# A change to a kernel

A Trainium2 kernel in raw Bass. Each change is traced through the code before it is run; then its result is given, and at the end why.

## The inputs

From the reference program:

~~~python
D_MODEL = 1024
BATCH = 1
SEQ = 1024
DEPTH = 1
DEC_BATCH = 1
DEC_SEQ = 64
PAST_LEN = 512
CHUNK = 64
N_META = 16
HEAD_DIM = 64
R_HEADS = 8
R_WIDTH = R_HEADS * HEAD_DIM
DECAY_LORA = 64
AAA_LORA = 64
GATE_LORA = 128
R_COLS = 3 * R_WIDTH + DECAY_LORA + AAA_LORA + GATE_LORA
LNX_EPS = 64e-5
A_HEADS = 8
A_KV_HEADS = 2
A_GROUP = A_HEADS // A_KV_HEADS
A_WIDTH = A_HEADS * HEAD_DIM
A_KV_WIDTH = A_KV_HEADS * HEAD_DIM
WINDOW = 128
WIN_CHUNKS = WINDOW // CHUNK
SCALE = HEAD_DIM ** -0.5
N_BUCKETS = 32
MAX_DISTANCE = 128
MIX_WIDTH = R_WIDTH + A_WIDTH
IN_COLS = R_COLS + A_WIDTH + 2 * A_KV_WIDTH
D_FF = 4 * D_MODEL
NORM_EPS = 1e-6
NEG = -1e30
kernel_name = 'hymba_rwkv7_swa_sink_stream_step'
~~~

The reference program's inputs, by name, type and shape:

~~~text
x_prompt: float32 [1, 1024, 1024]
x_sample: float32 [1, 64, 1024]
state_wkv: float32 [1, 1, 8, 64, 64]
state_shift: float32 [1, 1, 1, 1792]
cache_win_k: float32 [1, 1, 128, 2, 64]
cache_win_v: float32 [1, 1, 128, 2, 64]
cache_meta_k: float32 [1, 1, 16, 2, 64]
cache_meta_v: float32 [1, 1, 16, 2, 64]
meta_tokens: float32 [16, 1024]
rel_bias: float32 [32, 8]
norm1: float32 [1, 1024]
w_in: float32 [1, 1024, 2560]
mu_shift: float32 [1, 1792]
w0: float32 [1, 512]
w2: float32 [1, 64, 512]
a0: float32 [1, 512]
a2: float32 [1, 64, 512]
g2: float32 [1, 128, 512]
k_k: float32 [1, 512]
k_a: float32 [1, 512]
r_k: float32 [1, 8, 64]
lnx_w: float32 [1, 512]
lnx_b: float32 [1, 512]
q_norm: float32 [1, 64]
k_norm: float32 [1, 64]
attn_sink: float32 [1, 8]
attn_out_norm: float32 [1, 512]
w_out: float32 [1, 1024, 1024]
norm2: float32 [1, 1024]
w_up: float32 [1, 1024, 4096]
w_down: float32 [1, 4096, 1024]
~~~

## The kernel

This version passes the check below. Parts that the changes do not touch are left out, as marked.

~~~python
from contextlib import ExitStack
import numpy as np
import concourse.bass as bass
from concourse import mybir
F32 = mybir.dt.float32
F32R = mybir.dt.float32r
ALU = mybir.AluOpType
ACT = mybir.ActivationFunctionType
AX_X = mybir.AxisListType.X
P = 128
D_MODEL, SEQ, N_META, DEC_SEQ = 1024, 1024, 16, 64
CHUNK, HD = 64, 64
PAD = 48
T = PAD + N_META + SEQ + DEC_SEQ
NT = T // P
S0 = T - DEC_SEQ
KT = D_MODEL // P
RT = 14
QT = 4
NU = 20
K_AT, V_AT = 18, 19
GROUPS = [(PAD, 384 - PAD), (384, 384), (768, 384)]
# ... lines 23 to 27 left out
NEG = -1e30
ROWS = dict(shift=(0, 14), mu=(14, 14), w0=(28, 4), a0=(32, 4), kk=(36, 4), ka=(40, 4), rk=(44, 4), lnw=(48, 4),
            lnb=(52, 4), n1=(56, 8), n2=(64, 8), an=(72, 4), qn=(76, 1), kn=(77, 1))
NROW = 78
class Count:
    def __init__(self, sem, per=1):
        self.sem, self.per = sem, per
    def n(self, step, k=0):
        return step * self.per + (k + 1)
def build_program(nc, i, o, stop=99):
    with ExitStack() as whole:
        used = []
        def sem(name, per=1):
            used.append(nc.alloc_semaphore(name))
            return Count(used[-1], per)
# ... lines 43 to 47 left out
        def sb(name, shape, dt=F32, ctx=whole, side="left"):
            return ctx.enter_context(nc.sbuf_tensor(name, shape, dt, side=side))
        ident = sb("ident", [P, P])
        ones = sb("ones", [P, P])
        ones_bd = sb("ones_bd", [P, P])
        par = sb("par", [P, NROW])
        eps = sb("eps", [P, 4])
        last_p = sb("last_p", [P, 2, RT])
        w_stage = sb("w_stage", [P, 2, KT, P])
# ... lines 57 to 71 stand in the diff
def three_pass(pe, out, hi, lo, x_hi, x_lo, first, last):
    pe.matmul(out, hi, x_hi, start=first, stop=False)
    pe.matmul(out, hi, x_lo, start=False, stop=False)
    return pe.matmul(out, lo, x_hi, start=False, stop=last)
def phase_project(nc, i, o, s):
    sem, sb, proj, ident, ones_bd, par, eps = (s[k] for k in "sem sb proj ident ones_bd par eps".split())
    w_stage, bank, col, last_p = (s[k] for k in "w_stage bank col last_p".split())
    with ExitStack() as ctx:
        w_hi = sb("w_hi", [P, 2, KT, P], F32R, ctx)
        w_lo = sb("w_lo", [P, 2, KT, P], F32R, ctx)
# ... lines 82 to 95 stand in the diff
        x_turned, x_gained = sem("x_turned"), sem("x_gained", 2)
        xhi_ok, xlo_ok = sem("xhi_ok"), sem("xlo_ok")
        w_in_sem = [sem("w_loaded0"), sem("w_loaded1")]
        whi_ok, wlo_ok = sem("whi_ok"), sem("wlo_ok")
        acc_full, acc_read = sem("acc_full", 3), sem("acc_read", 3)
# ... lines 101 to 145 stand in the diff
                        sp.wait_ge(whi_ok.sem, whi_ok.n(pos - 2))
                        sp.wait_ge(wlo_ok.sem, wlo_ok.n(pos - 2))
                    if halves:
                        for h in range(2):
                            sp.dma_start(w_stage[:, slot, :, 64 * h:64 * h + 64],
                                         w_cols[:, :, c0 + 256 * h:c0 + 256 * h + 64]).then_inc(w_in_sem[slot].sem, 16)
                    else:
# ... lines 153 to 210 stand in the diff
                def evac(pos, slot, u):
                    for g, (c, n) in enumerate(GROUPS):
                        act.wait_ge(acc_full.sem, acc_full.n(pos, g))
# ... lines 214 to 292 stand in the diff
                        dve.wait_ge(acc_full.sem, acc_full.n(pos - 2, 2))
                    dve.tensor_tensor(w_lo[:, slot], w_stage[:, slot], w_hi[:, slot].bitcast(F32), ALU.subtract).then_inc(wlo_ok.sem, 1)
                def mix(pos, u):
                    dve.wait_ge(acc_read.sem, acc_read.n(pos, 2))
                    pu = proj[:, u] if isinstance(u, int) else proj[:, bass.ds(u, 1)].rearrange("p a n -> p (a n)")
# ... lines 298 to 371 stand in the diff
    with ExitStack() as ctx:
        def buf(name, shape):
# ... lines 374 to 380 stand in the diff
        Z2, L2 = buf("Z2", [P, 2, 512]), buf("L2", [P, 2, 512])
        enL, SQ, KE, BB = buf("enL", [P, 512]), buf("SQ", [P, 512]), buf("KE", [P, 512]), buf("BB", [P, 512])
        elc = buf("elc", [P, 8])
        AZ, btok, ktok, vtok = buf("AZ", [P, 8, P]), buf("btok", [P, 512]), buf("ktok", [P, 512]), buf("vtok", [P, 512])
        Ab = w_stage[:].rearrange("p s k c -> p (s k c)").rearrange("p (h c) -> p h c", h=8)
        Ak = buf("Ak", [P, 8, 256])
        X, XT, Pm, Ml = buf("X", [P, 8, P]), buf("XT", [P, 8, P]), buf("Pm", [P, 8, P]), buf("Ml", [P, 8, P])
        WU = X
        Tr, Gm = buf("Tr", [P, 2, 4, 64]), ktok[:].rearrange("p (e a v) -> p e a v", e=2, a=4)
        Qm = btok[:].rearrange("p (a t) -> p a t", a=4)
        Ha, Hb, Hs, Hp = (buf(f"H{n}", [P, 4, 64]) for n in "absp")
        ys, yq = buf("ys", [P, 512]), buf("yq", [P, 512])
        qst, kst, vs = buf("qst", [P, 2, 4, 64]), buf("kst", [P, 2, 144]), buf("vs", [P, 192])
        vtk, vmt, vms = buf("vtk", [P, 2, P]), buf("vmt", [16, P]), buf("vms", [16, P])
# ... lines 395 to 450 stand in the diff
                for hl in range(2):
                    rows = slice(64 * hl, 64 * hl + 64)
                    dve.tensor_scalar(sink[rows], sink8[rows].rearrange("p (r x) -> p r x", x=2)[:, :, hl], -1.0, None, ALU.mult)
            @block.scalar
            def _(act):
                act.dma_start(st_in, i["wkv"].rearrange("h i j -> i h j")).then_inc(st_ok.sem, 16)
                act.dma_start(ck[0:16], i["cmk"]).then_inc(ck_in.sem, 16)
                act.dma_start(ck[16:80], i["ck"][64:128]).then_inc(ck_in.sem, 16)
# ... lines 459 to 466 stand in the diff
                    act.activation(dst[:, 0:P], bank[1 + b][:, 0:P], ACT.Copy)
                    act.activation(dst[0:64, P:2 * P], bank[1 + b][0:64, P:2 * P], ACT.Copy)
                    act.activation(dst[0:16, 2 * P:3 * P], bank[1 + b][0:16, 2 * P:3 * P], ACT.Copy).then_inc(kv_c.sem, 1)
                    act.wait_ge(kv_c.sem, kv_c.n(b))
                    for name, rows, c, lo in (("wk_p", P, 0, 0), ("wk_s", 64, 1, 64), ("mk_p", 16, 2, 0)):
                        if b:
                            name = name.replace("k", "v", 1)
                        act.dma_start(o[name].rearrange("a b t k d -> (a b t) (k d)")[lo:lo + rows],
                                      dst[0:rows, P * c:P * c + P]).then_inc(outs.sem, 16)
                act.activation(vmt[:], bank[2][0:16, 2 * P:3 * P], ACT.Copy)
# ... lines 477 to 487 stand in the diff
                    pe.transpose(bank[1 + b][0:16, 2 * P:3 * P], proj[:, u, PAD:64], ident[:]).then_inc(kv_t.sem, 1)
                pe.wait_ge(st_ok.sem, 16)
                pe.wait_ge(ck_in.sem, 32)
                for p in range(4):
                    pe.transpose(bank[3][:, 64 * p:64 * p + 64], st_in[:, P * p:P * p + P], ident[0:64, 0:64])
                pe.transpose(bank[4][:, 0:80], ck, ident[0:80, 0:80]).then_inc(st_t.sem, 1)
SCHEDULE = [("tr_a", 4), ("tr_b", 0), ("tr_k", 5), ("tr_v", 3),
# ... lines 495 to 516 left out
        self.at = {n: (b, sum(c == b for _, c in SCHEDULE[:k])) for k, (n, b) in enumerate(SCHEDULE)}
# ... lines 518 to 531 left out
def loop_heads(nc, i, o, s, v):
    sem, proj, ident, ones_bd, eps, bank, col = (s[k] for k in "sem proj ident ones_bd eps bank col".split())
    tri, lvl, reset, id2, w2, a2, g2, bias, sink = (v[k] for k in "tri lvl reset id2 w2 a2 g2 bias sink".split())
    AR, Bt, Kt, bh, kh, vst, Z2, L2, enL, SQ, KE, BB, elc = (v[k] for k in "AR Bt Kt bh kh vst Z2 L2 enL SQ KE BB elc".split())
    AZ, btok, ktok, vtok, Ab, Ak, X, XT, Pm, Ml, WU = (v[k] for k in "AZ btok ktok vtok Ab Ak X XT Pm Ml WU".split())
    Tr, Gm, Qm, Ha, Hb, Hs, Hp, ys, yq = (v[k] for k in "Tr Gm Qm Ha Hb Hs Hp ys yq".split())
    qst, kst, vs, vtk, vmt, vms, ksm, Lg, PT, PTm, nm, sm, sk = (
        v[k] for k in "qst kst vs vtk vmt vms ksm Lg PT PTm nm sm sk".split())
# ... lines 540 to 546 left out
    yq_ok, yrs, yn_ok, yg_ok, yb_ok = (sem(n) for n in "yq_ok yrs yn_ok yg_ok yb_ok".split())
    mx_ok, nm_ok, sk_ok, se_ok, pe_ok, den_ok, rec_ok, p_ok = (
        sem(n, 2) for n in "mx_ok nm_ok sk_ok se_ok pexp_ok den_ok rec_ok p_ok".split())
    hp_t, hp_c, done, cache_k, cache_v = (sem(n) for n in "hp_t hp_c wkv_out cache_k cache_v".split())
# ... lines 551 to 568 left out
    with nc.Block() as block:
        @block.tensor
        def _(pe):
# ... lines 572 to 590 left out
            def prep_kk(j):
# ... lines 592 to 594 left out
                pe.matmul(b[:], ones_bd[:], SQ[:], start=True, stop=True).then_inc(full("kk'"), 1)
# ... lines 596 to 1304 left out
    sb = s["sb"]
# ... lines 1306 to 1313 left out
            v[name] = s["sem"](f"h_{name}")
# ... lines 1315 to 1317 left out
    sem, proj, eps, bank, col, ones = (s[k] for k in "sem proj eps bank col ones".split())
    x_hi, x_lo = v["x_hi"], v["x_lo"]
    s["wo_in"] = [sem(f"wo_loaded{b}", 48) for b in range(2)]
    sq_ok, sum_ok, ln_ok, rs_ok, scaled, hi_ok, lo_ok = (
        sem(f"mix_{n}") for n in "sq sum ln rs scaled hi lo".split())
# ... lines 1323 to 1354 left out
                dve.scalar_tensor_tensor(out=tile(4 + t), in0=tile(4 + t), scalar=col("an", t), in1=proj[:, 8, PAD:T],
                                         op0=ALU.mult, op1=ALU.mult).then_inc(scaled.sem, 1)
# ... lines 1357 to 1366 left out
    w, c, slot = i["w_out"], slice(P * m, P * m + P), m % 2
    for rows, k, src in ((slice(0, P), slice(0, 4), w[0:512, c].rearrange("(k p) c -> p k c", p=P)),
                         (slice(0, 64), slice(4, 8), w[512:768, c].rearrange("(k p) c -> p k c", p=64)),
                         (slice(64, P), slice(4, 8), w[768:1024, c].rearrange("(k p) c -> p k c", p=64))):
        sp.dma_start(s["w_stage"][rows, slot, k, :], src).then_inc(s["wo_in"][slot].sem, 16)
# ... lines 1372 to 1379 left out
    pe.wait_ge(v["sq_ok"].sem, v["sq_ok"].n(k))
    if g == 2 and m == 0:
        pe.wait_ge(v["ln_ok"].sem, v["ln_ok"].n(0))
# ... lines 1383 to 1389 left out
        act.wait_ge(v["nrm_ok"].sem, v["nrm_ok"].n(KT * g - 1))
    act.activation(rs, s["bank"][6 + g % 2][:, 0:n], ACT.Ln, bias=s["eps"][:, 0:1], scale=1.0 / D_MODEL).then_inc(v["ln_ok"].sem, 1)
    act.wait_ge(v["ln_ok"].sem, v["ln_ok"].n(g))
    act.activation(rs, rs, ACT.Exp, scale=-0.5).then_inc(v["rs_ok"].sem, 1)
# ... lines 1394 to 1396 left out
    dve.wait_ge(v["rs_ok"].sem, v["rs_ok"].n(g))
    if k >= 2:
        dve.wait_ge(v["nlo_ok"].sem, v["nlo_ok"].n(k - 2))
    dve.scalar_tensor_tensor(out=v["xn"][:, k % 2, 0:n], in0=v["hT"][:, m, c:c + n], scalar=s["col"]("n2", m),
                             in1=v["rs"][:, 0:n], op0=ALU.mult, op1=ALU.mult).then_inc(v["nrm_ok"].sem, 1)
def norm_upper(act, s, v, k):
    c, n = GROUPS[k // KT]
    act.wait_ge(v["nrm_ok"].sem, v["nrm_ok"].n(k))
    act.activation(v["x_hi"][:, k % KT, c:c + n], v["xn"][:, k % 2, 0:n], ACT.Copy).then_inc(v["nhi_ok"].sem, 1)
# ... lines 1406 to 1408 left out
    dve.tensor_tensor(v["x_lo"][:, k % KT, c:c + n], v["xn"][:, k % 2, 0:n], v["x_hi"][:, k % KT, c:c + n].bitcast(F32),
                      ALU.subtract).then_inc(v["nlo_ok"].sem, 1)
def project_out(nc, i, s, v):
    sem, sb, ident, w_stage, bank = (s[k] for k in "sem sb ident w_stage bank".split())
    x_hi, x_lo, hT = v["x_hi"], v["x_lo"], v["hT"]
    XS = 4
# ... lines 1415 to 1426 left out
                def load_x(t):
                    if t >= XS:
                        sp.wait_ge(full.sem, full.n((t - XS) // 3 * KT + KT - 1))
                    dst, done = xs[:, t % XS], xs_in[t % XS].sem
                    if t == 0:
                        sp.dma_start(dst[48:64, :], i["meta"]).then_inc(done, 16)
                        sp.dma_start(dst[64:128, :], i["x_prompt"][0:64, :]).then_inc(done, 16)
                    elif t < NT - 1:
                        sp.dma_start(dst, i["x_prompt"][128 * t - 64:128 * t + 64, :]).then_inc(done, 16)
                    else:
                        sp.dma_start(dst[0:64, :], i["x_prompt"][SEQ - 64:SEQ, :]).then_inc(done, 16)
                        sp.dma_start(dst[64:128, :], i["x_sample"]).then_inc(done, 16)
# ... lines 1439 to 1509 left out
    sp.dma_start(s["w_stage"][:, slot], w[:, :, bass.ds(u * P, P)]).then_inc(s["up_in"][slot].sem, 16)
def mlp(nc, i, o, s, v):
    sem, sb, ident, w_stage, bank, up_in = (s[k] for k in "sem sb ident w_stage bank up_in".split())
    x_hi, x_lo, hT = v["x_hi"], v["x_lo"], v["hT"]
# ... lines 1514 to 1520 left out
        uw_hi, uw_lo = (sb(f"uw_{n}", [P, 2, KT, P], F32R, ctx) for n in ("hi", "lo"))
        dw_hi, dw_lo = (sb(f"dw_{n}", [P, 2, D_MODEL], F32R, ctx) for n in ("hi", "lo"))
        u_hi, u_lo = (sb(f"u_{n}", [P, 2, 2, T], F32R, ctx) for n in ("hi", "lo"))
# ... lines 1524 to 1710 left out
                def turn(g):
                    pe.wait_ge(dn_add.sem, dn_add.n(NB - 1, KT * g + 7))
                    for t in range(3 * g, 3 * g + 3):
                        lo = 64 if t == 0 else 0
                        if 0 < t < 7:
                            pe.wait_ge(y_act.sem, y_act.n(t - 1))
                            pe.wait_ge(y_dve.sem, y_dve.n(t - 1))
                        for m in range(KT):
                            mm = pe.transpose(bank[y_bank(t) + m // 4][0:P - lo, P * (m % 4):P * (m % 4) + P],
                                              hT[:, m, P * t + lo:P * t + P], ident[:])
                        mm.then_inc(y_full.sem, 1)
# ... lines 1722 to 1738 left out
    rel = np.arange(208) - 143
# ... lines 1740 to 1748 left out
    lvl = [((a[:, None] >> (l + 1)) == (a[None, :] >> (l + 1))) & (((a[:, None] >> l) & 1) == 0) & (((a[None, :] >> l) & 1) == 1)
           for l in range(6)]
# ... lines 1751 to 1784 left out
~~~

## The check

Each version is built for the chip and then run in the instruction-level simulator with its race detector on. The run must end, and the outputs must be finite and agree with the reference within bounds. A version can fail by a data race, a semaphore race, a deadlock, NaN or inf, wrong values, a read of memory that it has not written, or a refusal by the build. The simulator fills memory that was never written with NaN and refuses most reads of bytes that still belong to an earlier tile.

## Change 1, to the kernel above

~~~diff
--- before.py
+++ after.py
@@ -57,15 +57,19 @@
         bank = [whole.enter_context(nc.psum_tensor(f"bank{b}", [P, 512], F32)) for b in range(8)]
         projected = whole.enter_context(ExitStack())
         proj = sb("proj", [P, NU, T], F32, projected)
+        biased = whole.enter_context(ExitStack())
+        bias = sb("bias", [P, 4, 4, 144], F32, biased, "right")
         def col(name, t=0, n=1):
             a = ROWS[name][0] + t
             return par[:, a:a + n]
         s = dict(sem=sem, sb=sb, proj=proj, ident=ident, ones=ones, ones_bd=ones_bd, par=par, eps=eps, last_p=last_p,
-                 w_stage=w_stage, bank=bank, col=col)
+                 w_stage=w_stage, bank=bank, col=col, bias=bias,
+                 bv_dram=nc.dram_tensor("bias_vec", (8, 64, 208), F32, kind="Internal").ap())
         phase_project(nc, i, o, s)
         end_phase()
         if stop > 1:
             phase_heads(nc, i, o, s)
+            biased.close()
             end_phase()
         if stop > 2:
             phase_block(nc, i, o, s, projected.close)
@@ -82,14 +86,21 @@
         x_hi = sb("x_hi", [P, KT, T], F32R, ctx)
         x_lo = sb("x_lo", [P, KT, T], F32R, ctx)
         rows = sb("rows", [P, P], F32, ctx)
+        nsq = sb("nsq", [P, 3, 384], F32, ctx)
         stat = sb("stat", [P, NT], F32, ctx)
         diff = sb("diff", [P, T], F32, ctx)
-        x_tok = [proj[:, 14 + b, 0:D_MODEL] for b in range(2)]
-        x_nrm = [proj[:, 16 + b, 0:D_MODEL] for b in range(2)]
-        x_scl = [proj[:, 18 + b, 0:D_MODEL] for b in range(2)]
+        def lent(u):
+            return proj[:, u, 64:64 + D_MODEL]
+        NX = 4
+        x_tok = [lent(b) for b in range(NX)]
+        x_nrm = [lent(4 + b) for b in range(2)]
+        x_scl = [lent(6 + b) for b in range(2)]
+        rel, onehot, vec = lent(8)[0:32, 0:8], lent(8)[0:32, 64:272], lent(9)[0:8, 0:208]
         const_in = sem("const_in", 16)
         rows_in = sem("rows_in", 16)
-        x_in = [sem(f"x_in{b}", 16) for b in range(2)]
+        x_in = [sem(f"x_in{b}", 16) for b in range(NX)]
+        b_in, bvec_t, bvec_c, bvec_out, toep = sem("bias_w_in"), sem("bvec_t"), sem("bvec_c"), sem("bvec_out"), sem("toep")
+        bias, bv_dram = s["bias"], s["bv_dram"]
         pads = sem("pads")
         par_t, par_ok = sem("par_t"), sem("par_ok")
         x_sq, x_ln, x_rstd, x_scaled = sem("x_sq"), sem("x_ln"), sem("x_rstd"), sem("x_scaled")
@@ -101,45 +112,31 @@
         d_ok, d_fix, kept, mixed = sem("d_ok"), sem("d_fix"), sem("kept"), sem("mixed")
         sq_ok, sum_ok, ln_ok, rs_ok, nrm_ok = (sem(n) for n in ("sq_ok", "sum_ok", "ln_ok", "rs_ok", "nrm_ok"))
         low, wl_ok = sem("low"), sem("wl_ok")
-        out_t, out_c, last_t, last_c, done = sem("out_t"), sem("out_c"), sem("last_t"), sem("last_c"), sem("done", 16)
-        s["xo"] = None
+        N_ROW_LOADS = 17
+        X_COUNT = (32, 16, 16, 16, 48, 32, 32, 32, 80)
         w_cols = i["w_in"].rearrange("(k p) c -> p k c", p=P)
-        FIRST = 6
+        FIRST = 8
+        def toeplitz(hl, offset, step_q, n):
+            return bass.AP(bv_dram.tensor, hl * 64 * 208 + offset, [[208 + step_q, 64], [2 * 64 * 208, 4], [1, n]])
         with nc.Block() as block:
             @block.sync
             def _(sp):
                 def load_x(t):
-                    if t >= 2:
-                        sp.wait_ge(x_scaled.sem, x_scaled.n(t - 2))
-                    dst = x_tok[t % 2]
+                    if t >= NX:
+                        sp.wait_ge(x_scaled.sem, x_scaled.n(t - NX))
+                    dst, loaded = x_tok[t % NX], x_in[t % NX].sem
                     if t == 0:
-                        sp.dma_start(dst[48:64, :], i["meta"]).then_inc(x_in[0].sem, 16)
-                        sp.dma_start(dst[64:128, :], i["x_prompt"][0:64, :]).then_inc(x_in[0].sem, 16)
+                        sp.dma_start(dst[48:64, :], i["meta"]).then_inc(loaded, 16)
+                        sp.dma_start(dst[64:128, :], i["x_prompt"][0:64, :]).then_inc(loaded, 16)
                     elif t < NT - 1:
-                        sp.dma_start(dst, i["x_prompt"][128 * t - 64:128 * t + 64, :]).then_inc(x_in[t % 2].sem, 16)
+                        sp.dma_start(dst, i["x_prompt"][128 * t - 64:128 * t + 64, :]).then_inc(loaded, 16)
                     else:
-                        sp.dma_start(dst[0:64, :], i["x_prompt"][SEQ - 64:SEQ, :]).then_inc(x_in[0].sem, 16)
-                        sp.dma_start(dst[64:128, :], i["x_sample"]).then_inc(x_in[0].sem, 16)
-                for t in range(2):
+                        sp.dma_start(dst[0:64, :], i["x_prompt"][SEQ - 64:SEQ, :]).then_inc(loaded, 16)
+                        sp.dma_start(dst[64:128, :], i["x_sample"]).then_inc(loaded, 16)
+                load_x(0)
+                sp.dma_start(ident[:], i["c_ident"]).then_inc(const_in.sem, 16)
+                for t in range(1, NX):
                     load_x(t)
-                n = 0
-                for name, (at, cnt) in ROWS.items():
-                    src = i[name]
-                    if name == "an":
-                        for half in range(2):
-                            sp.dma_start(rows[at:at + 4, 64 * half:64 * half + 64],
-                                         src[256 * half:256 * half + 256].rearrange("(r d) -> r d", d=64)).then_inc(rows_in.sem, 16)
-                        n += 2
-                    elif cnt == 1:
-                        for half in range(2):
-                            sp.dma_start(rows[at:at + 1, 64 * half:64 * half + 64],
-                                         src.rearrange("(r d) -> r d", r=1)).then_inc(rows_in.sem, 16)
-                        n += 2
-                    else:
-                        sp.dma_start(rows[at:at + cnt, :], src.rearrange("(r d) -> r d", d=P)).then_inc(rows_in.sem, 16)
-                        n += 1
-                s["n_rows"] = n
-                sp.dma_start(ident[:], i["c_ident"]).then_inc(const_in.sem, 16)
                 sp.dma_start(ones_bd[:], i["c_ones"]).then_inc(const_in.sem, 16)
                 def fetch(pos, slot, c0, halves=False):
                     if not isinstance(pos, int) or pos >= 2:
@@ -153,58 +150,61 @@
                         sp.dma_start(w_stage[:, slot], w_cols[:, :, bass.ds(c0, P)]).then_inc(w_in_sem[slot].sem, 16)
                 for q in range(2):
                     fetch(q, q, RT * P + 64 * q, halves=True)
-                for t in range(2, NT):
+                for t in range(NX, NT):
                     load_x(t)
                 for q in range(2, QT):
                     fetch(q, q % 2, RT * P + 64 * q, halves=True)
+                sp.wait_ge(bvec_c.sem, bvec_c.n(0))
+                sp.dma_start(bv_dram, vec.unsqueeze(1).to_broadcast([8, 64, 208])).then_inc(bvec_out.sem, 16)
                 fetch(4, 0, K_AT * P)
                 fetch(5, 1, V_AT * P)
-                with sp.Fori(0, RT // 2) as it:
+                fetch(6, 0, 12 * P)
+                fetch(7, 1, 13 * P)
+                sp.wait_ge(bvec_out.sem, 16)
+                sp.wait_ge(pads.sem, pads.n(1))
+                for hl in range(2):
+                    half = slice(64 * hl, 64 * hl + 64)
+                    sp.dma_start(bias[half, 3, :, 16:144], toeplitz(hl, 79, -1, 128)).then_inc(toep.sem, 16)
+                    for var, off, step in ((0, 191, -1), (1, 127, -1), (2, 63, -1), (3, 0, 0)):
+                        sp.dma_start(bias[half, var, :, 0:16], toeplitz(hl, off, step, 16)).then_inc(toep.sem, 16)
+                with sp.Fori(0, 6) as it:
                     for sl in range(2):
                         fetch(it * 2 + (FIRST + sl), sl, it * (2 * P) + sl * P)
             @block.gpsimd
             def _(pool):
                 for v, e in enumerate((EPS, LNX_EPS, 1.0, -0.5)):
                     pool.memset(eps[:, v:v + 1], e)
+                pool.memset(x_tok[0][0:PAD, :], 0.0).then_inc(pads.sem, 1)
+                n = 0
+                for name, (at, cnt) in ROWS.items():
+                    src = i[name]
+                    if name == "an":
+                        for half in range(2):
+                            pool.dma_start(rows[at:at + 4, 64 * half:64 * half + 64],
+                                           src[256 * half:256 * half + 256].rearrange("(r d) -> r d", d=64)).then_inc(rows_in.sem, 16)
+                        n += 2
+                    elif cnt == 1:
+                        for half in range(2):
+                            pool.dma_start(rows[at:at + 1, 64 * half:64 * half + 64],
+                                           src.rearrange("(r d) -> r d", r=1)).then_inc(rows_in.sem, 16)
+                        n += 2
+                    else:
+                        pool.dma_start(rows[at:at + cnt, :], src.rearrange("(r d) -> r d", d=P)).then_inc(rows_in.sem, 16)
+                        n += 1
+                assert n == N_ROW_LOADS
+                pool.dma_start(rel, i["rel"]).then_inc(b_in.sem, 16)
+                pool.dma_start(onehot, i["c_bucket"]).then_inc(b_in.sem, 16)
                 pool.memset(s["ones"][:], 1.0)
-                pool.memset(proj[:, 0:RT, 0:PAD], 0.0)
-                pool.memset(x_tok[0][0:PAD, :], 0.0).then_inc(pads.sem, 1)
-                pool.wait_ge(xlo_ok.sem, xlo_ok.n(NT - 1))
-                pool.memset(proj[:, RT:NU, 0:PAD], 0.0).then_inc(pads.sem, 1)
-            def loaded(eng, pos, slot):
-                if isinstance(pos, int):
-                    v = {0: 32, 1: 32, 2: 64, 3: 64, 4: 80, 5: 80}.get(pos)
-                    if v is None:
-                        v = 80 + 16 * ((pos - FIRST - slot) // 2 + 1)
-                    eng.wait_ge(w_in_sem[slot].sem, v)
-                else:
-                    raise ValueError
+                pool.memset(proj[:, :, 0:PAD], 0.0)
+                pool.memset(bias[:, 0, :, 16:144], NEG)
+                pool.memset(bias[:, 1, :, 16:80], NEG).then_inc(pads.sem, 1)
+                pool.wait_ge(toep.sem, 160)
+                pool.tensor_copy(bias[:, 2, :, 16:144], bias[:, 3, :, 16:144])
+                pool.tensor_copy(bias[:, 1, :, 80:144], bias[:, 3, :, 80:144])
             @block.scalar
             def _(act):
-                act.preload_act_table_set("natural_log_exp_and_others")
-                act.wait_ge(pads.sem, pads.n(0))
-                for t in range(NT + 1):
-                    if t < NT:
-                        b = t % 2
-                        act.wait_ge(x_in[b].sem, 16 * (t // 2 + 1 + (b == 0) + (t == NT - 1)))
-                        if t >= 2:
-                            act.wait_ge(x_turned.sem, x_turned.n(t - 2))
-                        act.activation(x_scl[b], x_tok[b], ACT.Square, accum_out=stat[:, t:t + 1]).then_inc(x_sq.sem, 1)
-                        act.wait_ge(x_sq.sem, x_sq.n(t))
-                        act.activation(stat[:, t:t + 1], stat[:, t:t + 1], ACT.Ln, bias=eps[:, 0:1],
-                                       scale=1.0 / D_MODEL).then_inc(x_ln.sem, 1)
-                        act.wait_ge(x_ln.sem, x_ln.n(t))
-                        act.activation(stat[:, t:t + 1], stat[:, t:t + 1], ACT.Exp, scale=-0.5).then_inc(x_rstd.sem, 1)
-                    if t >= 1:
-                        u = t - 1
-                        act.wait_ge(x_gained.sem, x_gained.n(u, 1))
-                        act.activation(x_hi[:, :, P * u:P * u + P], x_nrm[u % 2].rearrange("p (k c) -> p k c", k=KT),
-                                       ACT.Copy).then_inc(xhi_ok.sem, 1)
                 def hi(pos, slot, w=None):
-                    if w is None:
-                        loaded(act, pos, slot)
-                    else:
-                        act.wait_ge(w_in_sem[slot].sem, w)
+                    act.wait_ge(w_in_sem[slot].sem, {0: 32, 1: 64, 2: 80, 3: 96}[pos // 2] if w is None else w)
                     if not isinstance(pos, int) or pos >= 2:
                         act.wait_ge(acc_full.sem, acc_full.n(pos - 2, 2))
                     act.activation(w_hi[:, slot], w_stage[:, slot], ACT.Copy).then_inc(whi_ok.sem, 1)
@@ -214,79 +214,93 @@
                         act.activation(proj[:, bass.ds(u, 1), c:c + n].rearrange("p a n -> p (a n)") if not isinstance(u, int)
                                        else proj[:, u, c:c + n],
                                        bank[3 * slot + g][:, 0:n], ACT.Copy).then_inc(acc_read.sem, 1)
-                hi(0, 0)
-                hi(1, 1)
-                act.wait_ge(xlo_ok.sem, xlo_ok.n(NT - 1))
+                def head_squares(m):
+                    for g, (c, n) in enumerate(GROUPS):
+                        act.wait_ge(acc_read.sem, acc_read.n(m, g))
+                        if m > 0:
+                            act.wait_ge(nrm_ok.sem, nrm_ok.n(3 * m - 3 + g))
+                        act.activation(nsq[:, g, 0:n], proj[:, 14 + m, c:c + n], ACT.Square).then_inc(sq_ok.sem, 1)
+                def head_rstd(m):
+                    for g, (c, n) in enumerate(GROUPS):
+                        k = 3 * m + g
+                        act.wait_ge(sum_ok.sem, sum_ok.n(k))
+                        act.activation(nsq[:, g, 0:n], bank[6 + k % 2][:, 0:n], ACT.Ln, bias=eps[:, 0:1], scale=1.0 / HD).then_inc(ln_ok.sem, 1)
+                        act.wait_ge(ln_ok.sem, ln_ok.n(k))
+                        act.activation(nsq[:, g, 0:n], nsq[:, g, 0:n], ACT.Exp, scale=-0.5).then_inc(rs_ok.sem, 1)
+                def x_upper(t):
+                    act.wait_ge(x_gained.sem, x_gained.n(t, 1))
+                    act.activation(x_hi[:, :, P * t:P * t + P], x_nrm[t % 2].rearrange("p (k c) -> p k c", k=KT),
+                                   ACT.Copy).then_inc(xhi_ok.sem, 1)
+                act.preload_act_table_set("natural_log_exp_and_others")
+                act.wait_ge(pads.sem, pads.n(0))
+                for t in range(NT):
+                    b = t % 2
+                    act.wait_ge(x_in[t % NX].sem, X_COUNT[t])
+                    if t >= 2:
+                        act.wait_ge(x_turned.sem, x_turned.n(t - 2))
+                    act.activation(x_scl[b], x_tok[t % NX], ACT.Square, accum_out=stat[:, t:t + 1]).then_inc(x_sq.sem, 1)
+                    act.wait_ge(x_sq.sem, x_sq.n(t))
+                    act.activation(stat[:, t:t + 1], stat[:, t:t + 1], ACT.Ln, bias=eps[:, 0:1],
+                                   scale=1.0 / D_MODEL).then_inc(x_ln.sem, 1)
+                    act.wait_ge(x_ln.sem, x_ln.n(t))
+                    act.activation(stat[:, t:t + 1], stat[:, t:t + 1], ACT.Exp, scale=-0.5).then_inc(x_rstd.sem, 1)
+                    if t >= 2:
+                        x_upper(t - 2)
+                    if t in (4, 6):
+                        hi(t // 2 - 2, t // 2 - 2)
+                    if t == 4:
+                        act.wait_ge(bvec_t.sem, bvec_t.n(0))
+                        act.activation(vec, bank[3][0:8, 0:208], ACT.Copy).then_inc(bvec_c.sem, 1)
+                x_upper(NT - 2)
+                x_upper(NT - 1)
                 evac(0, 0, 14)
+                head_squares(0)
                 for pos in range(2, FIRST):
                     hi(pos, pos % 2)
-                    evac(pos - 1, (pos - 1) % 2, 14 + pos - 1)
-                hi(6, 0)
-                evac(5, 1, 19)
-                hi(7, 1)
-                evac(6, 0, 0)
-                with act.Fori(1, RT // 2) as it:
-                    hi(it * 2 + FIRST, 0, it * 16 + 96)
-                    evac(it * 2 + (FIRST - 1), 1, it * 2 - 1)
-                    hi(it * 2 + (FIRST + 1), 1, it * 16 + 96)
-                    evac(it * 2 + FIRST, 0, it * 2)
-                evac(FIRST + RT - 1, 1, RT - 1)
-                act.wait_ge(acc_read.sem, acc_read.n(FIRST + RT - 1, 2))
-                for m, u in enumerate((14, 15, 16, 17, 18)):
-                    for g, (c, n) in enumerate(GROUPS):
-                        k = 3 * m + g
-                        b = k % 2
-                        if k >= 2:
-                            act.wait_ge(nrm_ok.sem, nrm_ok.n(k - 2))
-                        if k < 2:
-                            act.wait_ge(mixed.sem, mixed.n(RT - 1))
-                        sqv = diff[:, 512 * b:512 * b + n]
-                        act.activation(sqv, proj[:, u, c:c + n], ACT.Square).then_inc(sq_ok.sem, 1)
-                        act.wait_ge(sum_ok.sem, sum_ok.n(k))
-                        act.activation(sqv, bank[b][:, 0:n], ACT.Ln, bias=eps[:, 0:1], scale=1.0 / HD).then_inc(ln_ok.sem, 1)
-                        act.wait_ge(ln_ok.sem, ln_ok.n(k))
-                        act.activation(sqv, sqv, ACT.Exp, scale=-0.5).then_inc(rs_ok.sem, 1)
-                act.wait_ge(mixed.sem, mixed.n(RT - 1))
+                    evac(pos - 1, (pos - 1) % 2, 12 if pos == 7 else 14 + pos - 1)
+                    if pos <= 6:
+                        head_rstd(pos - 2)
+                    if pos <= 5:
+                        head_squares(pos - 1)
+                hi(8, 0, 112)
+                evac(7, 1, 13)
+                hi(9, 1, 112)
+                evac(8, 0, 0)
                 k = 0
-                for v, scale in ((proj[0:64, 12, PAD:T], -2.0), (proj[:, 13, PAD:T], -1.0)):
+                for n, (v, scale) in enumerate(((proj[0:64, 12, PAD:T], -2.0), (proj[:, 13, PAD:T], -1.0))):
+                    act.wait_ge(mixed.sem, mixed.n(n))
                     act.activation(v, v, ACT.Exp, scale=scale).then_inc(low.sem, 1)
                     act.wait_ge(low.sem, low.n(k))
                     act.activation(v, v, ACT.Ln, bias=eps[0:v.shape[0], 2:3]).then_inc(low.sem, 1)
                     act.wait_ge(low.sem, low.n(k + 1))
                     act.activation(v, v, ACT.Exp, scale=-1.0).then_inc(low.sem, 1)
                     k += 3
-                act.wait_ge(last_t.sem, last_t.n(0))
-                act.activation(rows[0:2 * RT, :], bank[2][0:2 * RT, 0:P], ACT.Copy).then_inc(last_c.sem, 1)
-                act.wait_ge(last_c.sem, last_c.n(0))
-                for b, name in enumerate(("shift_p", "shift_s")):
-                    act.dma_start(o[name].rearrange("a b c (r d) -> (a b c r) d", d=P), rows[RT * b:RT * b + RT, :]).then_inc(done.sem, 16)
-                act.wait_ge(done.sem, 32)
-            def gained(dve, t, gain):
-                dve.wait_ge(x_turned.sem, x_turned.n(t))
-                xn = x_nrm[t % 2].rearrange("p (k c) -> p k c", k=KT)
-                if t >= 2:
-                    dve.wait_ge(xhi_ok.sem, xhi_ok.n(t - 2))
-                for h in range(2):
-                    src = bank[4 + 2 * (t % 2) + h][:].rearrange("p (k c) -> p k c", k=4)
-                    dve.tensor_tensor(xn[:, 4 * h:4 * h + 4], src, gain[:, 4 * h:4 * h + 4].to_broadcast([P, 4, P]),
-                                      ALU.mult).then_inc(x_gained.sem, 1)
-                dve.wait_ge(xhi_ok.sem, xhi_ok.n(t))
-                dve.tensor_tensor(x_lo[:, :, P * t:P * t + P], xn, x_hi[:, :, P * t:P * t + P].bitcast(F32),
-                                  ALU.subtract).then_inc(xlo_ok.sem, 1)
-                dve.wait_ge(xlo_ok.sem, xlo_ok.n(t))
+                with act.Fori(1, 6) as it:
+                    hi(it * 2 + FIRST, 0, it * 16 + 112)
+                    evac(it * 2 + (FIRST - 1), 1, it * 2 - 1)
+                    hi(it * 2 + (FIRST + 1), 1, it * 16 + 112)
+                    evac(it * 2 + FIRST, 0, it * 2)
+                evac(NU - 1, 1, 11)
             @block.vector
             def _(dve):
                 dve.wait_ge(par_t.sem, par_t.n(0))
                 dve.tensor_copy(par[:], bank[7][:, 0:NROW]).then_inc(par_ok.sem, 1)
                 dve.wait_ge(par_ok.sem, par_ok.n(0))
                 gain = col("n1", 0, 8).unsqueeze(2)
-                for t in range(NT):
-                    b = t % 2
+                def x_scale(t):
                     dve.wait_ge(x_rstd.sem, x_rstd.n(t))
-                    dve.tensor_scalar(x_scl[b], x_tok[b], stat[:, t:t + 1], None, ALU.mult).then_inc(x_scaled.sem, 1)
-                    if t >= 1:
-                        gained(dve, t - 1, gain)
-                gained(dve, NT - 1, gain)
+                    dve.tensor_scalar(x_scl[t % 2], x_tok[t % NX], stat[:, t:t + 1], None, ALU.mult).then_inc(x_scaled.sem, 1)
+                def x_gain(t):
+                    dve.wait_ge(x_turned.sem, x_turned.n(t))
+                    for h in range(2):
+                        src = bank[4 + 2 * (t % 2) + h][:].rearrange("p (k c) -> p k c", k=4)
+                        dve.tensor_tensor(x_nrm[t % 2].rearrange("p (k c) -> p k c", k=KT)[:, 4 * h:4 * h + 4], src,
+                                          gain[:, 4 * h:4 * h + 4].to_broadcast([P, 4, P]), ALU.mult).then_inc(x_gained.sem, 1)
+                def x_lower(t):
+                    dve.wait_ge(xhi_ok.sem, xhi_ok.n(t))
+                    dve.tensor_tensor(x_lo[:, :, P * t:P * t + P], x_nrm[t % 2].rearrange("p (k c) -> p k c", k=KT),
+                                      x_hi[:, :, P * t:P * t + P].bitcast(F32), ALU.subtract).then_inc(xlo_ok.sem, 1)
+                    dve.wait_ge(xlo_ok.sem, xlo_ok.n(t))
                 def lo(pos, slot):
                     dve.wait_ge(whi_ok.sem, whi_ok.n(pos))
                     if not isinstance(pos, int) or pos >= 2:
@@ -298,74 +312,104 @@
                     dve.tensor_tensor(diff[:, PAD:T], pu[:, PAD - 1:T - 1], pu[:, PAD:T], ALU.subtract)
                     dve.tensor_copy(last_p[:, 0, bass.ds(u, 1)], pu[:, S0 - 1:S0])
                     dve.tensor_copy(last_p[:, 1, bass.ds(u, 1)], pu[:, T - 1:T]).then_inc(d_ok.sem, 1)
-                    dve.wait_ge(d_ok.sem, d_ok.n(u))
+                    dve.wait_ge(d_ok.sem, d_ok.n(pos - 6))
                     dve.tensor_tensor(diff[:, S0:S0 + 1], par[:, bass.ds(u, 1)], pu[:, S0:S0 + 1], ALU.subtract).then_inc(d_fix.sem, 1)
-                    dve.wait_ge(d_fix.sem, d_fix.n(u))
+                    dve.wait_ge(d_fix.sem, d_fix.n(pos - 6))
                     dve.scalar_tensor_tensor(out=pu[:, PAD:T], in0=diff[:, PAD:T], scalar=par[:, bass.ds(u + ROWS["mu"][0], 1)],
                                              in1=pu[:, PAD:T], op0=ALU.mult, op1=ALU.add).then_inc(mixed.sem, 1)
-                    dve.wait_ge(mixed.sem, mixed.n(u))
-                for pos in range(FIRST + 1):
+                    dve.wait_ge(mixed.sem, mixed.n(pos - 6))
+                def head_norm(m):
+                    for g, (c, n) in enumerate(GROUPS):
+                        dve.wait_ge(rs_ok.sem, rs_ok.n(3 * m + g))
+                        dve.scalar_tensor_tensor(out=proj[:, 14 + m, c:c + n], in0=proj[:, 14 + m, c:c + n],
+                                                 scalar=col("kn" if m == 4 else "qn"), in1=nsq[:, g, 0:n],
+                                                 op0=ALU.mult, op1=ALU.mult).then_inc(nrm_ok.sem, 1)
+                for t in range(NT):
+                    x_scale(t)
+                    if t >= 1:
+                        x_gain(t - 1)
+                    if t >= 2:
+                        x_lower(t - 2)
+                    if t in (4, 6):
+                        lo(t // 2 - 2, t // 2 - 2)
+                x_gain(NT - 1)
+                x_lower(NT - 2)
+                x_lower(NT - 1)
+                for pos in range(2, FIRST):
                     lo(pos, pos % 2)
-                lo(7, 1)
-                mix(FIRST, 0)
-                with dve.Fori(1, RT // 2) as it:
+                    if pos <= 6:
+                        head_norm(pos - 2)
+                dve.wait_ge(pads.sem, pads.n(1))
+                mix(6, 12)
+                lo(8, 0)
+                mix(7, 13)
+                lo(9, 1)
+                mix(8, 0)
+                dve.wait_ge(low.sem, low.n(2))
+                dve.tensor_scalar(proj[0:64, 12, PAD:T], proj[0:64, 12, PAD:T], 2.0, -1.0, ALU.mult, ALU.add).then_inc(wl_ok.sem, 1)
+                with dve.Fori(1, 6) as it:
                     lo(it * 2 + FIRST, 0)
                     mix(it * 2 + (FIRST - 1), it * 2 - 1)
                     lo(it * 2 + (FIRST + 1), 1)
                     mix(it * 2 + FIRST, it * 2)
-                mix(FIRST + RT - 1, RT - 1)
-                for m, u in enumerate((14, 15, 16, 17, 18)):
-                    for g, (c, n) in enumerate(GROUPS):
-                        k = 3 * m + g
-                        dve.wait_ge(rs_ok.sem, rs_ok.n(k))
-                        dve.scalar_tensor_tensor(out=proj[:, u, c:c + n], in0=proj[:, u, c:c + n],
-                                                 scalar=col("kn" if u == 18 else "qn"), in1=diff[:, 512 * (k % 2):512 * (k % 2) + n],
-                                                 op0=ALU.mult, op1=ALU.mult).then_inc(nrm_ok.sem, 1)
-                dve.wait_ge(low.sem, low.n(2))
-                dve.tensor_scalar(proj[0:64, 12, PAD:T], proj[0:64, 12, PAD:T], 2.0, -1.0, ALU.mult, ALU.add).then_inc(wl_ok.sem, 1)
+                mix(NU - 1, 11)
             @block.tensor
             def _(pe):
-                pe.wait_ge(rows_in.sem, 16 * s["n_rows"])
-                pe.wait_ge(const_in.sem, 32)
-                pe.transpose(bank[7][:, 0:NROW], rows[0:NROW, :], ident[0:NROW, 0:NROW]).then_inc(par_t.sem, 1)
-                for t in range(NT):
+                def turn(t):
                     pe.wait_ge(x_scaled.sem, x_scaled.n(t))
-                    if t == 1:
-                        pe.wait_ge(par_ok.sem, par_ok.n(0))
                     if t >= 2:
                         pe.wait_ge(x_gained.sem, x_gained.n(t - 2, 1))
                     for k in range(KT):
                         mm = pe.transpose(bank[4 + 2 * (t % 2) + k // 4][:, P * (k % 4):P * (k % 4) + P],
                                           x_scl[t % 2][:, P * k:P * k + P], ident[:])
                     mm.then_inc(x_turned.sem, 1)
-                def unit(pos, slot, first=False):
+                def product(pos, slot, g, ks):
+                    c, n = GROUPS[g]
+                    for k in ks:
+                        mm = three_pass(pe, bank[3 * slot + g][:, 0:n], w_hi[:, slot, k], w_lo[:, slot, k],
+                                        x_hi[:, k, c:c + n], x_lo[:, k, c:c + n], k == 0, k == KT - 1)
+                    return mm
+                def unit(pos, slot):
                     pe.wait_ge(wlo_ok.sem, wlo_ok.n(pos))
-                    for g, (c, n) in enumerate(GROUPS):
-                        if first:
-                            pe.wait_ge(xlo_ok.sem, xlo_ok.n(3 * g + 2))
+                    for g in range(3):
                         if not isinstance(pos, int) or pos >= 2:
                             pe.wait_ge(acc_read.sem, acc_read.n(pos - 2, g))
-                        for k in range(KT):
-                            mm = three_pass(pe, bank[3 * slot + g][:, 0:n], w_hi[:, slot, k], w_lo[:, slot, k],
-                                            x_hi[:, k, c:c + n], x_lo[:, k, c:c + n], k == 0, k == KT - 1)
-                        mm.then_inc(acc_full.sem, 1)
-                for pos in range(FIRST):
-                    unit(pos, pos % 2, pos == 0)
-                with pe.Fori(0, RT // 2) as it:
-                    for sl in range(2):
-                        unit(it * 2 + (FIRST + sl), sl)
-                for m in range(5):
+                        product(pos, slot, g, range(KT)).then_inc(acc_full.sem, 1)
+                def head_sums(m):
                     for g, (c, n) in enumerate(GROUPS):
                         k = 3 * m + g
                         pe.wait_ge(sq_ok.sem, sq_ok.n(k))
-                        if k < 2:
-                            pe.wait_ge(acc_read.sem, acc_read.n(FIRST + RT - 2, g))
-                        else:
-                            pe.wait_ge(rs_ok.sem, rs_ok.n(k - 2))
-                        pe.matmul(bank[k % 2][:, 0:n], ones_bd[:], diff[:, 512 * (k % 2):512 * (k % 2) + n],
-                                  start=True, stop=True).then_inc(sum_ok.sem, 1)
-                pe.wait_ge(mixed.sem, mixed.n(RT - 1))
-                pe.transpose(bank[2][0:2 * RT, 0:P], last_p[:].rearrange("p a b -> p (a b)"), ident[:]).then_inc(last_t.sem, 1)
+                        if k >= 2:
+                            pe.wait_ge(ln_ok.sem, ln_ok.n(k - 2))
+                        pe.matmul(bank[6 + k % 2][:, 0:n], ones_bd[:], nsq[:, g, 0:n], start=True, stop=True).then_inc(sum_ok.sem, 1)
+                pe.wait_ge(rows_in.sem, 16 * N_ROW_LOADS)
+                pe.wait_ge(const_in.sem, 32)
+                pe.transpose(bank[7][:, 0:NROW], rows[0:NROW, :], ident[0:NROW, 0:NROW]).then_inc(par_t.sem, 1)
+                turn(0)
+                pe.wait_ge(par_ok.sem, par_ok.n(0))
+                for t in range(1, 6):
+                    turn(t)
+                    if t == 3:
+                        pe.wait_ge(b_in.sem, 32)
+                        pe.matmul(bank[3][0:8, 0:208], rel, onehot, start=True, stop=True).then_inc(bvec_t.sem, 1)
+                pe.wait_ge(wlo_ok.sem, wlo_ok.n(0))
+                pe.wait_ge(xlo_ok.sem, xlo_ok.n(2))
+                product(0, 0, 0, range(0, 4))
+                turn(6)
+                product(0, 0, 0, range(4, 8)).then_inc(acc_full.sem, 1)
+                turn(7)
+                turn(8)
+                for g in (1, 2):
+                    pe.wait_ge(xlo_ok.sem, xlo_ok.n(3 * g + 2))
+                    product(0, 0, g, range(KT)).then_inc(acc_full.sem, 1)
+                pe.wait_ge(bvec_c.sem, bvec_c.n(0))
+                for pos in range(1, FIRST):
+                    unit(pos, pos % 2)
+                    if pos <= 5:
+                        head_sums(pos - 1)
+                with pe.Fori(0, 6) as it:
+                    for sl in range(2):
+                        unit(it * 2 + (FIRST + sl), sl)
 def phase_heads(nc, i, o, s):
     sem, sb, proj, ident, ones_bd, par, eps = (s[k] for k in "sem sb proj ident ones_bd par eps".split())
     bank, col, w_stage = s["bank"], s["col"], s["w_stage"]
@@ -374,7 +418,6 @@
             return sb(name, shape, F32, ctx)
         tri, lvl, reset, id2 = buf("tri", [P, 256]), buf("lvl", [P, 6, P]), buf("reset", [P, 512]), buf("id2", [P, 64])
         w2, a2, g2 = buf("w2s", [64, 512]), buf("a2s", [P, 512]), buf("g2s", [P, 512])
-        bias = buf("bias", [P, 4, 4, 144])
         sink, zero1 = buf("sink", [P, 4]), buf("zero1", [P, 1])
         AR, Bt, Kt, bh, kh, vst = (buf("AR", [P, 4, 256]), buf("Bt", [P, 4, P]), buf("Kt", [P, 4, P]),
                                    buf("bh", [P, 4, P]), buf("kh", [P, 4, P]), buf("vst", [P, 4, P]))
@@ -395,56 +438,39 @@
         ksm = buf("ksm", [P, 80])
         Lg, PT, PTm = buf("Lg", [P, 4, 144]), buf("PT", [P, 512]), buf("PTm", [16, 512])
         nm, sm, sk = buf("nm", [P, 4]), buf("sm", [P, 4]), buf("sk", [P, 4])
-        bv_dram = nc.dram_tensor("bias_vec", (8, 64, 208), F32, kind="Internal").ap()
+        bias = s["bias"]
         setup_heads(nc, i, o, s, locals())
         loop_heads(nc, i, o, s, locals())
 def setup_heads(nc, i, o, s, v):
     sem, sb, proj, ident = (s[k] for k in "sem sb proj ident".split())
     bank = s["bank"]
-    bias, w2, a2, g2, tri, lvl = (v[k] for k in "bias w2 a2 g2 tri lvl".split())
-    reset, id2, sink, Hs, Ha, ksm, vms, vmt, bv_dram = (v[k] for k in "reset id2 sink Hs Ha ksm vms vmt bv_dram".split())
+    w2, a2, g2, tri, lvl = (v[k] for k in "w2 a2 g2 tri lvl".split())
+    reset, id2, sink, Hs, Ha, ksm, vms, vmt = (v[k] for k in "reset id2 sink Hs Ha ksm vms vmt".split())
     with ExitStack() as ctx:
         kvo = v["Lg"][:].rearrange("p a b -> p (a b)")
         st_in = v["AZ"][0:64].rearrange("p a b -> p (a b)")[:, 0:512]
         ck = v["Bt"][0:80, 0]
-        rel, onehot, vec = v["Kt"][0:32, 0, 0:8], v["bh"][0:32].rearrange("p a b -> p (a b)")[:, 0:208], v["kh"][0:8].rearrange("p a b -> p (a b)")[:, 0:208]
+        last_rows = kvo[0:2 * RT, 384:512]
         sink8 = v["Kt"][:, 0, 8:16]
         sink_in = sem("sink_in")
         kv2 = v["vst"][:].rearrange("p a b -> p (a b)")
-        s_in, b_in, st_ok = sem("setup_in"), sem("bias_w_in"), sem("states_in")
-        ck_in, bvec_t, bvec_c, bvec_out, toep = sem("ck_in"), sem("bvec_t"), sem("bvec_c"), sem("bvec_out"), sem("toep")
-        kv_t, kv_c, st_t, st_c, z0, bfin, outs = (sem(n) for n in "kv_t kv_c st_t st_c z0 bfin kv_outs".split())
-        def toeplitz(hl, offset, step_q, n):
-            return bass.AP(bv_dram.tensor, hl * 64 * 208 + offset, [[208 + step_q, 64], [2 * 64 * 208, 4], [1, n]])
+        s_in, st_ok = sem("setup_in"), sem("states_in")
+        ck_in, last_t, last_c, last_p = sem("ck_in"), sem("last_t"), sem("last_c"), s["last_p"]
+        kv_t, kv_c, st_t, st_c, outs = (sem(n) for n in "kv_t kv_c st_t st_c kv_outs".split())
         with nc.Block() as block:
             @block.sync
             def _(sp):
-                sp.dma_start(rel, i["rel"]).then_inc(b_in.sem, 16)
-                sp.dma_start(onehot, i["c_bucket"]).then_inc(b_in.sem, 16)
                 n = 0
                 for dst, src in ((w2[:], i["w2"]), (a2[64:128], i["a2"]), (g2[:], i["g2"]), (tri[:], i["c_tri"]),
                                  (lvl[:], i["c_lvl"]), (reset[:], i["c_reset"]), (id2[:], i["c_id2"]), (vms[:], i["cmv"])):
                     sp.dma_start(dst, src).then_inc(s_in.sem, 16)
                     n += 1
                 sp.dma_start(sink8, bass.AP(i["sink"].tensor, i["sink"].offset, [[0, P], [1, 8]])).then_inc(sink_in.sem, 16)
-                sp.wait_ge(bvec_c.sem, bvec_c.n(0))
-                sp.dma_start(bv_dram, vec.unsqueeze(1).to_broadcast([8, 64, 208])).then_inc(bvec_out.sem, 16)
-                sp.wait_ge(bvec_out.sem, 16)
-                for hl in range(2):
-                    rows = slice(64 * hl, 64 * hl + 64)
-                    sp.dma_start(bias[rows, 3, :, 16:144], toeplitz(hl, 79, -1, 128)).then_inc(toep.sem, 16)
-                    for var, off, step in ((0, 191, -1), (1, 127, -1), (2, 63, -1), (3, 0, 0)):
-                        sp.dma_start(bias[rows, var, :, 0:16], toeplitz(hl, off, step, 16)).then_inc(toep.sem, 16)
                 sp.wait_ge(s_in.sem, 16 * n)
             @block.gpsimd
             def _(pool):
                 pool.memset(a2[0:64], 0.0)
                 pool.memset(Ha[:], 0.0)
-                pool.memset(bias[:, 0, :, 16:144], NEG)
-                pool.memset(bias[:, 1, :, 16:80], NEG)
-                pool.wait_ge(toep.sem, 160)
-                pool.tensor_copy(bias[:, 2, :, 16:144], bias[:, 3, :, 16:144])
-                pool.tensor_copy(bias[:, 1, :, 80:144], bias[:, 3, :, 80:144]).then_inc(bfin.sem, 1)
             @block.vector
             def _(dve):
                 dve.wait_ge(sink_in.sem, 16)
@@ -459,8 +485,11 @@
                 n = 0
                 for name, src in (("wk_s", "ck"), ("wv_s", "cv")):
                     act.dma_start(o[name].rearrange("a b t k d -> (a b t) (k d)")[0:64], i[src][64:128]).then_inc(outs.sem, 16)
-                act.wait_ge(bvec_t.sem, bvec_t.n(0))
-                act.activation(vec, bank[0][0:8, 0:208], ACT.Copy).then_inc(bvec_c.sem, 1)
+                act.wait_ge(last_t.sem, last_t.n(0))
+                act.activation(last_rows, bank[0][0:2 * RT, 0:P], ACT.Copy).then_inc(last_c.sem, 1)
+                act.wait_ge(last_c.sem, last_c.n(0))
+                for b, name in enumerate(("shift_p", "shift_s")):
+                    act.dma_start(o[name].rearrange("a b c (r d) -> (a b c r) d", d=P), last_rows[RT * b:RT * b + RT, :]).then_inc(outs.sem, 16)
                 for b in range(2):
                     act.wait_ge(kv_t.sem, kv_t.n(b))
                     dst = (kvo, kv2)[b]
@@ -477,11 +506,10 @@
                 act.wait_ge(st_t.sem, st_t.n(0))
                 act.activation(Hs[:].rearrange("p a b -> p (a b)"), bank[3][:, 0:256], ACT.Copy)
                 act.activation(ksm[:], bank[4][:, 0:80], ACT.Copy).then_inc(st_c.sem, 1)
-                act.wait_ge(outs.sem, 16 * 8)
+                act.wait_ge(outs.sem, 16 * 10)
             @block.tensor
             def _(pe):
-                pe.wait_ge(b_in.sem, 32)
-                pe.matmul(bank[0][0:8, 0:208], rel, onehot, start=True, stop=True).then_inc(bvec_t.sem, 1)
+                pe.transpose(bank[0][0:2 * RT, 0:P], last_p[:].rearrange("p a b -> p (a b)"), ident[:]).then_inc(last_t.sem, 1)
                 for b, u in enumerate((K_AT, V_AT)):
                     pe.transpose(bank[1 + b][:, 0:P], proj[:, u, S0 - P:S0], ident[:])
                     pe.transpose(bank[1 + b][0:64, P:2 * P], proj[:, u, S0:T], ident[:])
~~~

### Trace

1. The diff, hunk by hunk.
 - Build: `bias` [P,4,4,144] moves to the right side of SBUF and lives through both phases. `bv_dram` moves into `s`.
 - Buffers: new `nsq`; x tiles, `rel`, `onehot` and `vec` are lent from `proj` units 0-9, columns 64:1088; `NX=4`; semaphores for the bias work; `FIRST=8`.
 - SP: loads reordered, bias DMAs added, fetches 6 and 7 (units 12, 13) made static, loop of 6.
 - Pool: row loads, bias fills and copies.
 - ACT, DVE and PE: x tiles pipelined, head norms moved between weight units onto banks 6 and 7, the low-rank sigmoids moved ahead of the loop.
 - Setup of heads: the bias work goes; the `last_p` transpose (bank 0, `last_rows`) comes in.

2. Space in phase one, per partition in bytes.
 - ident, ones and ones_bd 1536, par 312, eps 16, last_p 112, w_stage 8192, proj 92160, bias 9216.
 - w_hi and w_lo 16384, x_hi and x_lo 73728, rows 512, nsq 4608, stat 36, diff 4608.
 - The sum is 211420. The Trainium skill's SBUF page leaves about 208 KiB, 212992, after the descriptor scratch. The spare, about 1,400, covers rounding of the few small tensors. In the heads phase `bias` only changes sides, and `biased.close()` pops it after the left-side `ctx` has gone.

3. Does a lent range meet the pad memset or an early evacuation? `proj[:, :, 0:PAD]` ends at column 48 and `lent` starts at 64. Evacuations for positions 0-7 go to units 14-19, 12, 13, none of them lent. Unit 0 is first written by `evac(8, 0, 0)`, behind `acc_full`, which follows `xlo_ok` 9 and hence every x read. The DMA read of `vec` (unit 9) is closed by `sp.wait_ge(bvec_out.sem, 16)` ahead of the loop fetches, whose `w_in_sem` values ACT awaits.

4. x loads. Slot 0 receives 32 (t=0, two DMAs), 48 (t=4), 80 (t=8, two DMAs); slots 1-3 receive 16, then 32. `X_COUNT` is (32,16,16,16,48,32,32,32,80), a match. Load 4 waits `x_scaled.n(0)`=1, so no later increment can fill an earlier wait. Partitions 0-47 of tile 0 come from the memset that raises `pads` to 1, which ACT awaits. The row loads number 11 plim 2+2+2=17, equal to `N_ROW_LOADS`.

5. Correction to the wording of step 4: eleven single loads plus three pairs make 17. The constant holds.

6. x pipeline by hand. ACT trip t=2: wait `x_turned.n(0)`, Square into `x_scl[0]`, Ln, Exp, then `x_upper(0)` on `x_gained.n(0,1)`=2, which DVE gives in trip 1. DVE trip 2: scale 2, gain 1, lower 0.
 - Does gain(t) overwrite `x_nrm` still being read? gain(7) runs in trip 8 while lower(5) ran in trip 7 after `xhi_ok.n(5)`. gain(8) follows lower(6). Both readers have finished.
 - PSUM: `turn(t)` waits `x_gained.n(t-2,1)`. Bank 7 holds `par` until `par_ok`, awaited before `turn(1)`.

7. Can PE's split first product lock up? PE does turns 0-5, then waits `wlo_ok` 1 and `xlo_ok` 3; lower(2) and `lo(0,0)` both occur in DVE trip 4. ACT trip 4 waits `bvec_t`, given after `turn(3)`, which needs only x_scaled(3) and gain(1). ACT trip 8 needs `turn(6)`, which needs scale 6 and gain 4 from DVE trips 6 and 5. `turn(8)` needs scale 8 and gain 6. Each wait points to earlier work. The transposes between k=3 and k=4 use banks 4-7, while the open group sits in bank 0; `first_mm` clears only its own bank, so the partial sum survives.

8. Bank 3 holds the bias product; `pe.wait_ge(bvec_c.sem, ...)` precedes unit 1. Unit 1 also takes banks 4 and 5: the group-2 wait `xlo_ok.n(8)`=9 puts gain(8) behind it, and gain(7) on banks 6 and 7 as well.

9. Weights. Slot totals are 32, 64, 80, 96 for positions 0/1 to 6/7, then 112. The dictionary gives these, and the loop's `it*16+112` gives 128 at it=1 (position 10) and 192 at it=5. Fetch waits both `whi_ok` and `wlo_ok` of position-2.

10. Head norms, m=0. ACT evacuates position 0 and squares three groups. PE runs unit 1, then sums k=0,1 on banks 6,7; k=2 waits `ln_ok` 1. ACT runs `hi(2)`, `evac(1)`, `head_rstd(0)`; DVE runs `lo(2)`, `head_norm(0)`; ACT then squares m=1 behind `nrm_ok` 1-3.
 - Is `nsq` overwritten under PE? Ln waits `sum_ok`, Square waits `nrm_ok`.
 - Last: m=4 is unit 18, evacuated at ACT pos=5 and squared there; sums follow unit 5, rstd falls at pos=6, norm at DVE pos=6 with `kn`. No cycle appears.

11. Mix order. `mix(6,12)`, `lo(8)`, `mix(7,13)`, `lo(9)`, `mix(8,0)` against ACT `hi(7)`, `evac(6)`, `hi(8)`, `evac(7)`, `hi(9)`, `evac(8)`: each DVE wait meets an earlier ACT item. The semaphore indices became `pos - 6`, giving 0,1,2 and, in the loop, 3 to 12; the last, `mix(19,11)`, gives 13. Column 47 is zero by then, since DVE waits `pads.n(1)`=2.
 - Sigmoids wait `mixed.n(0)` and `n(1)`, exactly units 12 and 13. DVE's affine on unit 12 waits `low` 3, ACT's third write.
 - `diff` now belongs to DVE alone, and each `mix` waits its own `mixed` value before the next.

12. Bias. Ten DMAs give `toep` 160, Pool's wait. SP waits `pads` 2, after the memsets, so DMA and memset cannot cross. Variants: 0 memset plus 0:16, 1 memset 16:80 plus copy 80:144, 2 copied, 3 by DMA, each with 0:16 by DMA, so every byte is written. The two copies stay within each core's own partitions, so the skill's warning about consecutive Pool instructions does not bite. `end_phase` is left out; the phase boundary already carries `proj` and `par`.

13. Setup of heads. `last_rows` is `kvo[0:28, 384:512]`, while the k copies use columns 0:384. Bank 0 has only the new transpose among the printed lines. `last_t`, `last_c` and 2+2+6=10 `outs` DMAs match `16 * 10`. `rel` and its kin have no remaining reader there; `loop_heads` finds `bias` through `locals()`.

14. Nothing found fails. The riskiest new access is `x_gain` rewriting `x_nrm` between two readers, closed by `x_lower`'s `xhi_ok` and `xlo_ok` waits. The tight point of phase one is space, about 1,400 bytes spare. The forecast is a pass.

Verdict before the run: it passes the check (chance of passing: 83 in 100).

### Result

The version passed the check.

## Why change 1 passed

A near version failed with a data race:

~~~text
RaceCondition: Single-core race (core 0)
READ(proj) without proper synchronization with prior op WRITE(proj) which is Pool instruction #30, but this READ is only synchronized with Pool instructions through #9.
Prior Instruction I-162 :  PL Memset out=[dt.float32@proj_set:[[23040, 128], [1152, 20], [1, 48]]] mode=Const constant=0 
Current Instruction I-684 : DVE TensorTensor wait:S[acc_read]>=21 out=[dt.float32@diff_set+48:[[1152, 128], [1, 1104]]] in=[dt.float32@proj_set+13871:[[23040, 128], [1, 1104]], dt.float32@proj_set+13872:[[23040, 128], [1, 1104]]] op=AluOpType.subtract 
~~~

From that version to this one:

~~~diff
--- before.py
+++ after.py
@@ -340,4 +340,5 @@
                     if pos <= 6:
                         head_norm(pos - 2)
+                dve.wait_ge(pads.sem, pads.n(1))
                 mix(6, 12)
                 lo(8, 0)
~~~

The easiest place to break was the shift in `mix`. `diff[:, PAD:T]` reads `pu[:, PAD - 1:T - 1]`, so it takes column 47, which only Pool's zero fill writes. The change delays that fill: `pool.memset(proj[:, :, 0:PAD], 0.0)` now comes after the first `pads` increment, the row loads and `s["ones"]`. In the kernel before, the fill of units 0 to 13 stood ahead of that increment. ACT awaited it, and DVE was ordered behind ACT through `x_rstd`.

Now only the second increment, on Pool's last bias memset, follows the fill. `dve.wait_ge(pads.sem, pads.n(1))`, value 2, stands before `mix(6, 12)` and orders all later mixes too.

The near version lacks exactly that line, and its message names the pair. Pool's memset covers 20 units by 48 columns; the DVE subtract reads from offset 13871 = 12 × 1152 + 47, which is unit 12, column 47. The read's `acc_read` wait of 21 is `acc_read.n(6, 2)`, which follows ACT's evacuation and says nothing about the later Pool memset. The rule behind the message and the code: a reader on another engine must be ordered behind an increment on the write itself or on a later compute instruction of the writer's engine, or behind a drain of that engine after the write. Here the fill has no increment of its own, and the bias memset behind it carries one.

On a chip. No chip run of this version is shown, and a pass in the simulator leaves that open.

The trace in hindsight. The forecast was right. Step 11 decided it: "Column 47 is zero by then, since DVE waits `pads.n(1)`=2" is the line the near version lacks. Step 14 named `x_gain` as the riskiest access instead; the near run shows column 47 to be the tighter spot, though step 11 had closed it.

No conclusion of a step proved false here. One detail of step 7 is wrong: only `turn(6)` stands between k=3 and k=4, and it writes banks 4 and 5, not 4-7; the open group in bank 0 is untouched either way. Recounted: the space sum 211420 with about 1,400 spare, 17 row loads, slot totals 32, 64, 80, 96 and 112, `toep` 160, `outs` 10 × 16, and `mixed` indices 0 to 13 all hold.

Step 12 rested on `end_phase`, which is left out. The pass settles, for the checker, the space margin, PE's split first product and the order of head norms and mixes.

To carry over. When a fill moves behind an earlier semaphore increment, list every reader that was ordered only through that increment, including reads one column outside the data range, and check that each now waits for the later one.
